# A change to a kernel

A Trainium2 kernel in raw Bass. Each change is traced through the code before it is run; then its result is given, and at the end why.

## The inputs

From the reference program:

~~~python
D_MODEL = 1024
BATCH = 1
SEQ = 256
DEPTH = 1
ATT_Q_HEADS = 8
ATT_KV_HEADS = 2
ATT_HEAD_DIM = 64
WINDOW = 128
ATT_BLOCK = 128
GLA_HEADS = 4
GLA_DK = 64
GLA_DV = 128
GLA_GATE_RANK = 16
GLA_GATE_NORMALIZER = 16.0
GLA_CHUNK = 64
N_EXPERTS = 32
TOP_K = 4
D_EXPERT = 1024
SWIGLU_LIMIT = 7.0
SWIGLU_ALPHA = 1.702
MOE_BLOCK = 128
NORM_EPS = 1e-6
ATT_WIDTH = ATT_Q_HEADS * ATT_HEAD_DIM
ATT_KV_WIDTH = ATT_KV_HEADS * ATT_HEAD_DIM
GLA_K_WIDTH = GLA_HEADS * GLA_DK
GLA_V_WIDTH = GLA_HEADS * GLA_DV
MIX_WIDTH = ATT_WIDTH + GLA_V_WIDTH
IN_SPLITS = (ATT_WIDTH, ATT_KV_WIDTH, ATT_KV_WIDTH, GLA_K_WIDTH, GLA_K_WIDTH, GLA_V_WIDTH, GLA_V_WIDTH, GLA_GATE_RANK)
IN_WIDTH = 2 * ATT_WIDTH + 2 * ATT_KV_WIDTH + 2 * GLA_K_WIDTH + 2 * GLA_V_WIDTH + GLA_GATE_RANK - ATT_WIDTH
D_FF = 2816
A_HEADS = 8
A_HEAD_DIM = 64
A_WIDTH = A_HEADS * A_HEAD_DIM
MOBA_BLOCK = 256
MOBA_TOPK = 3
Q_CHUNK = 64
G_GROUPS = 8
G_CHUNK = 128
G_WIDTH = 512
G_GROUP_DIM = G_WIDTH // G_GROUPS
def setup_inputs(seed=0):
    out = dict(first_inputs(seed))
    for name, value in second_inputs(seed + 1).items():
        if name != "x":
            out[name + "_2"] = value
    return out
def setup_inputs(seed=0):
    import zlib
    import numpy as np
    out = dict(_drawn_inputs(seed))
    spreads = {}
    factors = {'g_post_mix': 4.626,
     'g_post_ffn': 8.0,
     'g_gla_norm': 2.715,
     'sinks': 4.359,
     'b_router': 3.606,
     'b_mlp1': 7.807,
     'b_mlp2': 8.0,
     'ffn1_norm_2': 2.792,
     'mix_norm_2': 2.812,
     'gmlp_ln_g_2': 8.0,
     'gmlp_ln_b_2': 45.82,
     'gmlp_b_s_2': 3.798,
     'b_gate_2': 8.0,
     'ffn2_norm_2': 3.149}
    for name, (base, spread) in spreads.items():
        noise = np.random.default_rng([zlib.crc32(name.encode()), seed]).standard_normal(out[name].shape)
        drawn = base * np.exp(spread * noise) if base else spread * noise
        out[name] = __import__('jax').numpy.asarray(drawn.astype(out[name].dtype))
    for name, factor in factors.items():
        out[name] = (out[name] * factor).astype(out[name].dtype)
    return out
~~~

## The kernel

This version passes the check below. Parts that the changes do not touch are left out, as marked.

~~~python
from contextlib import ExitStack
import numpy as np
import concourse.bass as bass
from concourse import mybir
F32 = mybir.dt.float32
F32R = mybir.dt.float32r
BF16 = mybir.dt.bfloat16
I32 = mybir.dt.int32
U32 = mybir.dt.uint32
A = mybir.AluOpType
F = mybir.ActivationFunctionType
AX = mybir.AxisListType.X
NEG = -1.0e30
EPS = 1e-6
LIMIT = 7.0
# ... lines 16 to 19 left out
NE = 32
# ... lines 21 to 39 left out
    def hit(self, *name):
        self.n += 1
        assert self.count[name if len(name) > 1 else name[0]] == self.n, (name, self.n)
        return self.sem, 1
# ... lines 44 to 54 left out
    def hit(self, *key):
        return self.sems[self.loads[key][0]], 16
# ... lines 57 to 60 left out
MOE_LOADS = [(kind, e, k) for e in range(NE) for kind, ks in (("w1", range(8)), ("w2", W2_ORDER)) for k in ks]
# ... lines 62 to 65 left out
def ffn_units(n):
    first = [("gate", 0), ("up", 0), ("gate", 1), ("up", 1)]
    first += [("down", 0), ("gate", 2)] if n == 1 else [("gate", 2), ("down", 0)]
    first += [("up", 2), ("down", 1)]
    for f in range(3, 22):
        first += [("gate", f), ("up", f), ("down", f - 1)]
# ... lines 72 to 80 left out
POOL_UNITS = ((1, "gate", 0), (2, "down", 0),
              ("q", 2), ("k", 3), ("g", 3, 1), ("g", 5, 0), ("zu", 2), ("zu", 3))
def ffn_loads(n):
    return [(f"ffn{n}_w_{w}", s, (n, w, 2 * s), (n, w, 2 * s + 1)) for s in range(11) for w in ("gate", "up", "down")]
# ... lines 85 to 90 left out
def build(nc, I, out):
    with ExitStack() as ctx:
# ... lines 93 to 105 left out
        def sig(name, *names):
            return Sig(sem(name), list(names))
# ... lines 108 to 111 left out
        bank = [ctx.enter_context(nc.psum_tensor(f"bank{i}", [128, 512], F32)) for i in range(8)]
        P = RING * SLOT
        Q = P + 136
        SC = Q + 4032
# ... lines 116 to 132 left out
        ident = at("ident", Q + 512, [128])
# ... lines 134 to 156 left out
        pos = at("pos", Q + 3968, [2, 32])
# ... lines 158 to 185 left out
        xb = at("xb", SC + 2048, [3, 2, 1024], BF16)
# ... lines 187 to 195 left out
        b1 = at("b1", SC + 1024, [2048], BF16)[0:96]
# ... lines 197 to 207 left out
        R = SC + 15360
# ... lines 209 to 220 left out
        sel = at("sel", R + 880, [32], BF16)[0:96]
# ... lines 222 to 224 left out
        SGT = at("SGT", SC + 6656, [2, 256])
        glu, sg, lin = [at(n, SC + 7296 + 512 * i, [512]) for i, n in enumerate(("glu", "sg", "lin"))]
        aT = at("aT", SC + 8832, [4, 128])
        ysb = at("ysb", SC + 9344, [2, 512])
        X = SC + 10368
        iotx = at("iotx", X, [128])
        Sx = at("Sx", X + 128, [2, 32], BF16)
        SGx = at("SGx", X + 160, [2, 128])
# ... lines 233 to 243 left out
        UG, UL, Y, M = bank[0], bank[1], bank[6], bank[7]
# ... lines 245 to 276 left out
        rs2 = rsb.unsqueeze(1).to_broadcast([128, 2, 256])
# ... lines 278 to 280 left out
            return rr[:, 16 * t + i:16 * t + i + 1]
        def junk2(t, i):
            return tmp2[:, t, 512 * i:512 * i + 512]
        GAIN = {"ffn1": 0, "mix": 8, "ffn2": 16}
        NORMS = ("ffn1", "mix", "ffn2")
        def pkg(norm, k):
            return pk2[:, GAIN[norm] + k:GAIN[norm] + k + 1]
        def unit_src(key):
            (name, s, _, _), i = HALF[key]
            return slot[ring.slot(name, s)][:, 1024 * i:1024 * i + 1024]
        d_pk, d_x, d_wup, d_b2, d_pk2, d_ws, d_ln, d_bs, d_fn = [
            sem(n) for n in ("d_pk", "d_x", "d_wup", "d_b2", "d_pk2", "d_ws", "d_ln", "d_bs", "d_fn")]
        d_b1 = [sem("d_b1_0"), sem("d_b1_1")]
        d_out = {tc: sem(f"d_out{tc[0]}{tc[1]}") for tc in BY_TOKEN}
        xT_p = sig("xT_p", *range(4))
        ada_p = sig("ada_p", *[(q, kt) for q in range(3) for kt in range(8)])
        mod_p = sig("mod_p", *range(3))
        win_p = sig("win_p", *WIN)
        qk_p = sig("qk_p", *range(8))
        turn_p = sig("turn_p", *[(c, h) for c in range(8) for h in range(2)])
        pv_p = sig("pv_p", *range(8))
        gla_p = sig("gla_p", "ga", "gl", "bT", "klt", "gt1_0", "gt1_1", "AT", "kv", "oo",
                    ("norm", 0), ("norm", 1), "brow")
        OUT_ORDER = [(0, 0), (1, 0), (2, 0), (3, 0), (0, 1), (1, 1), (4, 0), (5, 0), (6, 0), (7, 0), (2, 1), (3, 1),
                     (4, 1), (5, 1), (6, 1), (7, 1)]
        out_p = sig("out_p", *OUT_ORDER)
# ... lines 307 to 313 stand in the diff
        scat_p = sig("scat_p", *range(NE // 2 - 1), *[(t, d) for t in range(2) for d in range(2)])
        late_p = sig("late_p", "gT", "b2", ("gt2", 0), ("gt2", 1))
        turned_p = sig("turned_p", *[(n, b) for n in NORMS for b in (0, 1, 2, 3, "spread")])
        unit_p = sig("unit_p", *range(len(UNIT_KEYS)))
        end_p = sig("end_p", *[(w, tc) for w, order in (("ffn1", BY_COLUMN), ("wo", BY_COLUMN), ("ffn2", BY_TOKEN))
                               for tc in order[:3]])
        spat_p = sig("spat_p", 0, 1)
        const_v = sig("const_v", "eps", "ones", "onesv", "onesb", "four", "sel")
        start_v = sig("start_v", "add", "rec", "mul", "cs", ("xs", 0), ("xs", 1))
        mrow_v = sig("mrow_v", *range(3))
        mod_v = sig("mod_v", 0, "gm1", 1, 2)
        h1_v = sig("h1_v", 2, 3, 6, 7)
        hl_v = sig("hl_v", 0, 1)
        wl_v = sig("wl_v", *[(j, c) for j in SPLIT for c in range(2)])
        val_v = sig("val_v", "av", "gv")
        max_v = sig("max_v", "nsink", *[(n, c) for c in range(4) for n in ("max", "snm", "dif")])
        sm_v = sig("sm_v", *[(n, c) for c in range(4) for n in ("sum", "rec", "p")])
        PT_v = sig("PT_v", *range(8))
        pvl_v = sig("pvl_v", *range(8))
        gate_v = sig("gate_v", "z", "min", "g", "bT", "d2", "d1", "dec")
        gt1_v = sig("gt1_v", "gain", "diag")
        AT_v = sig("AT_v", *[(x, p) for x in range(2) for p in range(2)])
        sg_v = sig("sg_v", *[(n, i) for i in range(2) for n in ("add", "rec", "gf")])
        wol_v = sig("wol_v", *range(8))
        St_v = sig("St_v", *[(hp, n) for hp in range(2) for n in range(3)])
# ... lines 339 to 342 left out
        route_v = sig("route_v", "zb", ("part", 0), ("lb", 0), ("lg", 0), ("max", 0), ("idx", 0), ("eq", 0), ("hot", 0),
                      ("lb", 1), ("lg", 1), ("max", 1), ("idx", 1), ("eq", 1), ("hot", 1), ("part", 1, 0), "pos", "S",
                      "cnt", ("part", 1, 1), ("lo", 1, 0), ("lo", 1, 1))
        gates_v = sig("gates_v", "sub", "sum", "rec", "mul", ("m4", 0), ("m4", 1), "G")
        xTm_v = sig("xTm_v", "first", *range(NE))
        xT_v = sig("xT_v", "first", *range(NE))
        glu_v = sig("glu_v", *[(n, e) for e in range(NE) for n in ("glu", "lin", "s0", "a0", "s1", "a1")])
        ys_v = sig("ys_v", *range(NE))
# ... lines 351 to 371 left out
        spat_v = sig("spat_v", *[(n, i) for i in range(2) for n in ("add", "mul", "lo")])
# ... lines 373 to 394 left out
        sg_s = sig("sg_s", *range(NE))
        aT_s = sig("aT_s", *[(e, i) for e in range(NE) for i in range(2)])
        ys_s = sig("ys_s", *range(NE))
        SGT_s = sig("SGT_s", *range(NE // 2))
        gt2_s = sig("gt2_s", 0, 1)
        accq_s = sig("accq_s", *[(t, i) for t in range(2) for i in range(2)])
        fac_s = sig("fac_s", *[("ffn1", k) for k in ("ln", "exp")])
        facm_s = sig("facm_s", *[(t, k) for t in range(2) for k in ("ln", "exp")])
        nh_s = sig("nh_s", *[(n, k) for n in NORMS for k in range(8)])
        nsq_s = sig("nsq_s", *[(n, t) for n in NORMS for t in range(2)])
        rsb_s = sig("rsb_s", *NORMS)
        hi_s = sig("hi_s", *UNIT_KEYS)
        ffn_s = sig("ffn_s", *[(n, w, f) for n in (1, 2) for f in range(22) for w in ("sig", "ah")])
        gel_s = sig("gel_s", *[(x, n) for x in "uv" for n in ("sq", "sig")])
        zv_s = sig("zv_s", 0, 1)
        ex2_s = sig("ex2_s", *[(c, h) for c in range(4) for h in range(2)])
        sig_s = sig("sig_s", *range(8))
        mh_s = sig("mh_s", *range(8))
        spat_s = sig("spat_s", 0, 1)
        fin_s = sig("fin_s", "q0", "q10", ("ln", 0), ("exp", 0), "q11", "out0", ("ln", 1), ("exp", 1), "out1")
        const_g = sig("const_g", "ident0", "ident", "identb", "mask0", "mask1", "mask2", "mask", "tri0", "tri1",
                      "tri2", "tri", "stri0", "stri", "iota", "qz", "ATz", "iotx")
        gla_g = sig("gla_g", "kl", "km", "qm", ("qe", 0), ("qe", 1))
        AT_g = sig("AT_g", *[(x, p) for x in range(2) for p in range(2)])
        b1_g = sig("b1_g", ("r", 0), ("r", 1), ("s", 0), ("s", 1))
        part_g = sig("part_g", ("lo", 0), "end")
        posx_g = sig("posx_g", *range(NE))
        S_g = sig("S_g", *range(1, NE))
        SG_g = sig("SG_g", *range(NE))
        lo_g = sig("lo_g", *[key for key in UNIT_KEYS if key in POOL_UNITS])
# ... lines 425 to 431 stand in the diff
        def keep(pe, n, bk):
            for _ in range(n):
                pe.matmul(bk[:, 0:128], ident, ident, start=True, stop=True)
        def half(x):
            return slice(64 * x, 64 * x + 64)
        pair = [(bank[0], bank[1]), (bank[2], bank[3])]
        def pe_first(pe):
            def ada(q, k0, k1):
                bk = bank[4] if q == 0 else bank[5]
                if k0 == 0 and q < 2:
                    pe.wait_ge(*(start_v("cs") if q == 0 else kq_s("qT", 1)))
                for kt in range(k0, k1):
                    pe.wait_ge(*ring("ada", q, kt))
                    w = slot[ring.slot("ada", q, kt)]
                    for j in range(4):
                        mm = pe.matmul(bk[32 * j:32 * j + 32, :], cs[:, kt, :], w[:, 512 * j:512 * j + 512],
                                       start=(kt == 0), stop=(kt == 7), skip_group_check=True,
                                       tile_position=(0, 32 * j))
                    mm.then_inc(*ada_p.hit(q, kt))
                    if q == 0 and kt >= 5:
                        keep(pe, kt - 3, bank[6])
            def mod_cols(q, bk):
                pe.wait_ge(*mrow_v(q))
                for i in range(4):
                    mm = pe.transpose(bk[:, 128 * i:128 * i + 128], Mrow[:, 128 * i:128 * i + 128], ident)
                mm.then_inc(*mod_p.hit(q))
# ... lines 458 to 486 left out
            def qk(c):
# ... lines 488 to 491 left out
                for bk in pair[c % 2]:
                    pe.matmul(bk[:, 0:384], identb, mask, start=True, stop=False, skip_group_check=True)
# ... lines 494 to 497 left out
                for x, bk in enumerate(pair[c % 2]):
                    pe.matmul(bk[:, 0:128], qT[half(x), c, 0:128], kT[half(x), 0:128], start=False, stop=True,
                              skip_group_check=True)
                for x, bk in enumerate(pair[c % 2]):
                    mm = pe.matmul(bk[:, 128:384], qT[half(x), c, 128:256], kT[half(x), :], start=False, stop=True,
                                   skip_group_check=True)
                mm.then_inc(*qk_p.hit(c))
            def turn(c):
                pe.wait_ge(*sm_v("p", c))
                for x, bk in enumerate(pair[c % 2]):
                    for i in range(3):
                        mm = pe.transpose(bk[:, 128 * i:128 * i + 128], Pb[c % 2][:, x, 128 * i:128 * i + 128], ident)
                    mm.then_inc(*turn_p.hit(c, x))
            def values(c):
# ... lines 512 to 516 left out
                for t in range(2):
                    for x in range(2):
                        for kb in range(t + 1):
                            mm = pe.matmul(bk[half(x), 128 * t:128 * t + 128], av[:, kb, half(x)],
                                           PT[:, x, 128 * (t + kb):128 * (t + kb) + 128], start=(kb == 0),
                                           stop=(kb == t), skip_group_check=True, tile_position=(0, 64 * x))
# ... lines 523 to 530 left out
            pe.wait_ge(*const_g("ident"))
            for b in range(4):
                for k in range(2):
                    for t in range(2):
                        if b == 0 and k == 0:
                            pe.wait_ge(*start_v("xs", t))
                        mm = pe.transpose(bank[b][:, 256 * k + 128 * t:256 * k + 128 * t + 128],
                                          xs[:, t, 128 * (2 * b + k):128 * (2 * b + k) + 128], ident)
# ... lines 539 to 560 left out
            for kt in range(8):
                j = kt % 4
                mm = pe.matmul(bank[6][32 * j:32 * j + 32, 0:256], wga[:, kt, :], h1T[:, kt, :], start=(kt < 4),
                               stop=(kt >= 4), skip_group_check=True, tile_position=(0, 32 * j))
# ... lines 565 to 595 left out
            for t in range(2):
                for hp in range(2):
                    mm = pe.transpose(bank[6][:, 128 * (2 * t + hp):128 * (2 * t + hp) + 128],
                                      E2[:, hp, 128 * t:128 * t + 128], ident)
# ... lines 600 to 613 left out
            for hp in range(2):
                for n in range(4):
                    for x in range(2):
                        mm = pe.matmul(bank[x][half(n % 2), 64 * (2 * hp + n // 2):64 * (2 * hp + n // 2) + 64],
                                       E1n[half(x), hp, 64 * n:64 * n + 64], E1[half(x), hp, 64 * n:64 * n + 64],
                                       start=True, stop=True, skip_group_check=True)
# ... lines 620 to 631 left out
            for hp in range(2):
                for n in range(3):
                    for x in range(2):
                        mm = pe.matmul(kvb[n % 2][half(x), 128 * (2 * hp + n // 2):128 * (2 * hp + n // 2) + 128],
                                       klt[half(n % 2), n // 2, hp, half(x)],
                                       gv[half(n % 2), n // 2, 128 * (2 * hp + x):128 * (2 * hp + x) + 128],
                                       start=True, stop=True, skip_group_check=True)
# ... lines 639 to 646 left out
            for h in range(4):
                for t in range(2):
                    o = bank[2 + h // 2][:, 256 * (h % 2) + 128 * t:256 * (h % 2) + 128 * t + 128]
                    mm = pe.matmul(o, gv[:, t, 128 * h:128 * h + 128], AT[:, h % 2, 2 * (h // 2) + t, :], start=True,
                                   stop=False, skip_group_check=True)
                    for n in (2 * t, 2 * t + 1):
                        if n:
                            mm = pe.matmul(o[:, 64 * (n % 2):64 * (n % 2) + 64], St[:, h // 2, n - 1, :],
                                           qe[:, h % 2, h // 2, 64 * n:64 * n + 64], start=False, stop=True,
                                           skip_group_check=True)
# ... lines 657 to 683 left out
            def transposed(t, i):
# ... lines 685 to 687 left out
                for k in range(4):
                    kt = 4 * i + k
                    mm = pe.transpose(tb[t][i][:, 128 * k:128 * k + 128], x1[:, t, 128 * kt:128 * kt + 128], ident)
                mm.then_inc(*x1T_p.hit(t, i))
            def clear(t):
                for d in range(2):
                    pe.matmul(bank[2 + 2 * t + d][:, :], zb[0:32, :],
                              identb[0:32].unsqueeze(1).to_broadcast([32, 4, 128]), start=True, stop=True,
                              skip_group_check=True)
            def route(t):
                if t == 0:
                    pe.wait_ge(*rterm_v("wrg"))
                for kt in range(8):
# ... lines 701 to 703 left out
                    mm = pe.matmul(bank[t][32 * j:32 * j + 32, 0:128], wrg[:, kt, :],
                                   x1T[:, kt, 128 * t:128 * t + 128], start=(kt < 4), stop=(kt >= 4),
                                   skip_group_check=True, tile_position=(0, 32 * j))
# ... lines 707 to 748 left out
        def x_again(q):
            q.wait_ge(xstep, 4 + len(XSTEPS))
# ... lines 751 to 753 left out
        def x_again_pool(g):
            g.wait_ge(xstep, 4 + len(XSTEPS))
# ... lines 756 to 771 left out
        def pe_moe(pe):
            x_registers(pe, "pe")
            def bias(e):
                if e == 0:
                    pe.wait_ge(*const_v("sel"))
# ... lines 777 to 781 left out
                for Ub, o in ((UG, 0), (UL, 1)):
                    for j in range(2):
                        pe.matmul(Ub[half(j), :], sel[:, e:e + 1].to_broadcast([96, 64]),
                                  b1[:, 1024 * j + o:1024 * j + 1024:2], start=True, stop=False,
                                  skip_group_check=True, tile_position=(0, 64 * j))
            def gather_part(e, B, k0, k1):
# ... lines 788 to 790 left out
                for n, (kt, p, t) in enumerate(todo):
# ... lines 792 to 796 left out
                    mm = pe.matmul(B[:, 64 * (kt - k0):64 * (kt - k0) + 64], xb[:, p, t, 128 * kt:128 * kt + 128],
                                   Sb[e % 2][:, t, :], start=(n == 0), stop=(n == len(todo) - 1),
                                   skip_group_check=True)
                return mm
            def gather(e):
                if e == 0:
                    pe.wait_ge(*part_s("hi", 1))
                    pe.wait_ge(*route_v("S"))
                    gather_part(0, M, 0, 4).then_inc(*gath_p.hit("first"))
                    pe.wait_ge(*route_v("cnt"))
                    gather_part(0, Y, 4, 8).then_inc(*gath_p.hit(0))
# ... lines 808 to 810 left out
                    pe.wait_ge(*late_v("gT"))
                else:
                    pe.wait_ge(*xTm_v(e - 1))
                gather_part(e, M, 0, 8).then_inc(*gath_p.hit(e))
            def gates(p):
                pe.wait_ge(*SG_g(2 * p + 1))
                pe.wait_ge(*ys_s(2 * p))
                pe.wait_ge(*ys_v(2 * p))
                for x in range(2):
                    for t in range(2):
                        mm = pe.transpose(Y[:, 256 * x + 128 * t:256 * x + 128 * t + 128],
                                          SG[:, t, 64 * x:64 * x + 128], ident)
                mm.then_inc(*sg_p.hit(p))
            def gemm1(e):
                if e:
                    bias(e)
                for kt in range(8):
                    if e == 0 and kt == 0:
                        pe.wait_ge(*xT_v("first"))
                    elif kt == (0 if e else 4):
                        pe.wait_ge(*xT_v(e))
                    pe.wait_ge(*ring("w1", e, kt))
                    w = slot[ring.slot("w1", e, kt)]
                    for Ub, o in ((UG, 0), (UL, 1)):
                        for j in range(2):
# ... lines 836 to 841 stand in the diff
                pe.wait_ge(*xTm_v(SPARE))
                for j in range(4):
                    mm = pe.matmul(M[32 * j:32 * j + 32, 0:128], Gt[:, j // 2, :], ident, start=True, stop=True,
                                   skip_group_check=True, tile_position=(0, 32 * j))
                mm.then_inc(*late_p.hit("gT"))
                pe.wait_ge(d_b2, 64)
                pe.wait_ge(*late_v("gT"))
                for j in range(4):
                    r = slice(32 * j, 32 * j + 32)
                    mm = pe.matmul(acc[j // 2][j % 2][:, :], gT[r, :], b2[r, :], start=False, stop=True,
                                   skip_group_check=True, tile_position=(32 * j, 0))
                mm.then_inc(*late_p.hit("b2"))
            def scatter(p):
                pe.wait_ge(*SGT_s(p))
                pe.wait_ge(*ys_s(2 * p + 1))
                pe.wait_ge(*ys_v(2 * p + 1))
                for t in range(2):
                    for d in range(2):
                        mm = pe.matmul(acc[t][d][:, :], SGT[:, d, 128 * t:128 * t + 128], ysb[:, d, :], start=False,
                                       stop=True, skip_group_check=True)
                        if p == NE // 2 - 1:
                            mm.then_inc(*scat_p.hit(t, d))
                if p < NE // 2 - 1:
                    mm.then_inc(*scat_p.hit(p))
            def gemm2(e):
                for i, Ub in enumerate((UG, UL)):
                    if e == SPARE + 2:
                        pe.wait_ge(*gt2_s(i))
                    pe.wait_ge(*glu_v(f"a{i}", e))
                    for c in (2 * i, 2 * i + 1):
                        mm = pe.transpose(Ub[:, 128 * (c % 2):128 * (c % 2) + 128],
                                          lin[:, 256 * i + c % 2:256 * i + 256:2], ident)
                    mm.then_inc(*aT_p.hit(e, i))
                if e % 2:
                    pe.wait_ge(*SGT_s(e // 2))
                elif e:
                    pe.wait_ge(*ys_s(e - 1))
                    pe.wait_ge(*ys_v(e - 1))
                for n, f in enumerate((0, 1, 4, 5, 2, 3, 6, 7)):
                    j, c = divmod(f, 4)
                    if n % 4 == 0:
                        pe.wait_ge(*aT_s(e, n // 4))
                    if f % 2 == 0:
                        pe.wait_ge(*ring("w2", e, f // 2))
                    w = two(slot[ring.slot("w2", e, f // 2)])
                    for d in range(2):
                        r = half(d ^ e % 2)
                        mm = pe.matmul(Y[r, :], aT[:, c, half(j)], w[:, f % 2, 512 * d:512 * d + 512],
                                       start=(n == 0), stop=(n == 7), skip_group_check=True,
                                       tile_position=(0, r.start))
# ... lines 892 to 911 stand in the diff
                        mm = pe.matmul(Y[32 * j:32 * j + 32, :], xTx[:, kt, :],
                                       slot[ring.slot("w1", e, kt)][:, 512 * j:512 * j + 512], start=False,
                                       stop=(kt == 7), skip_group_check=True, tile_position=(0, 32 * j))
                mm.then_inc(xstep, 1)
            def x_down(e):
                pe.wait_ge(xstep, XS["turn"])
                for c in range(2):
                    mm = pe.transpose(Y[:, 128 * c:128 * c + 128], lx[:, c:256:2], ident)
                mm.then_inc(xstep, 1)
                pe.wait_ge(xstep, XS["down"])
                for f in range(8):
                    j, c = divmod(f, 2)
                    if c == 0:
                        pe.wait_ge(*ring("w2", e, j))
                    for d in range(4):
                        mm = pe.matmul(M[32 * d:32 * d + 32, 0:256], aTx[:, c, 32 * j:32 * j + 32],
                                       two(slot[ring.slot("w2", e, j)])[:, c, 256 * d:256 * d + 256],
                                       start=(f == 0), stop=(f == 7), skip_group_check=True,
                                       tile_position=(0, 32 * d))
                mm.then_inc(xstep, 1)
                for h in range(2):
                    pe.wait_ge(xstep, XS[f"scat{h}"])
                    for t in range(2):
                        for d in (h, h + 2):
                            mm = pe.matmul(acc[t][d // 2][:, 256 * (d % 2):256 * (d % 2) + 256],
                                           SGTx[32 * d:32 * d + 32, 128 * t:128 * t + 128],
                                           yx[32 * d:32 * d + 32, :], start=False, stop=True, skip_group_check=True,
                                           tile_position=(32 * d, 0))
# ... lines 940 to 974 left out
            gather(0)
            x_count(pe, "pe", 0)
            for e in range(NE):
# ... lines 978 to 984 left out
                if e + 1 < NE:
                    gather(e + 1)
                if e % 2:
                    gates(e // 2)
                if e + 1 < NE:
                    x_count(pe, "pe", e + 1)
                if e == SPARE + 2:
                    pe.wait_ge(*late_v("diag"))
                    for i, Ub in enumerate((UG, UL)):
                        pe.wait_ge(*glu_v(("glu", "lin")[i], e))
# ... lines 995 to 997 left out
            scatter(NE // 2 - 1)
# ... lines 999 to 1003 left out
        def ffn_jobs(n):
            jobs = [("gate", 0), ("up", 0), "spread", ("gate", 1), ("after", 0), ("up", 1), ("after", 1)]
            if n == 2:
                jobs[2:4] = [("gate", 1), "spread"]
            jobs += [("down", 0), ("gate", 2)] if n == 1 else [("gate", 2), ("down", 0)]
            jobs += [("up", 2), ("after", 2), ("down", 1)]
            for f in range(3, 22):
                jobs += [("gate", f), ("up", f), ("after", f), ("down", f - 1)]
# ... lines 1012 to 1015 left out
        def pe_second(pe):
# ... lines 1017 to 1036 left out
            def rows(key, bks, h, l, k, first, last, order=BY_TOKEN, low=None, end=None):
                wh_, wl_ = split_done(key), None
                for t, c in order:
                    tt, cc = slice(128 * t, 128 * t + 128), slice(512 * c, 512 * c + 512)
                    o = bks[2 * t + c][:, :]
                    pe.matmul(o, h[:, k, tt], wh_[:, cc], start=first, stop=False, skip_group_check=True)
                    if wl_ is None:
                        wl_ = split_done(key, low=True)
                    pe.matmul(o, h[:, k, tt], wl_[:, cc], start=False, stop=False, skip_group_check=True)
                    if low and (t, c) == order[0]:
                        pe.wait_ge(*low)
                    mm = pe.matmul(o, l[:, k, tt], wh_[:, cc], start=False, stop=last, skip_group_check=True)
# ... lines 1049 to 1051 left out
            def turned_by_tile(norm, bks, new_x, free):
                for c, t, b in [(c, t, 2 * c + i) for c in range(2) for t in range(2) for i in range(2)]:
# ... lines 1054 to 1058 left out
                    for kt in (2 * b, 2 * b + 1):
                        o = 256 * (kt % 2) + 128 * t
                        mm = pe.transpose(bks[b][:, o:o + 128], x1[:, t, 128 * kt:128 * kt + 128], ident)
                    if t == 1:
                        mm.then_inc(*turned_p.hit(norm, b))
            def turned(norm, bks, new_x, free):
                for b in range(4):
                    for sg_ in free[b]:
                        pe.wait_ge(*sg_)
                    for k in range(4):
# ... lines 1069 to 1071 left out
                        mm = pe.transpose(bks[b][:, 128 * k:128 * k + 128], x1[:, t, 128 * kt:128 * kt + 128], ident)
# ... lines 1073 to 1079 left out
            def ffn(n, spread_bank, spread_free, gu_free, down_free, order):
                norm = f"ffn{n}"
                for job in ffn_jobs(n):
# ... lines 1083 to 1089 left out
                    if w == "gate":
# ... lines 1091 to 1093 left out
                    elif w == "up":
# ... lines 1095 to 1102 left out
            pe.wait_ge(*ys_s(NE - 1))
            pe.wait_ge(*ys_v(NE - 1))
            keep(pe, 8, bank[6])
            turned_by_tile("ffn1", (bank[6], bank[7], bank[0], bank[1]), lambda t, c: x2_v("x", t, c),
                   ([], [SGT_s(NE // 2 - 1)], [aT_s(NE - 1, 0)], [aT_s(NE - 1, 1)]))
# ... lines 1108 to 1128 left out
            def qk(c):
# ... lines 1130 to 1138 left out
                for bk in bks:
                    pe.matmul(bk[:, 0:384], identb, mask, start=True, stop=False, skip_group_check=True)
                pe.wait_ge(*kq_v(c))
                for t in range(2):
                    for x, bk in enumerate(bks):
                        mm = pe.matmul(bk[:, 128 * t:128 + 256 * t], kq[half(x), c, 1, 128 * t:128 * t + 128],
                                       kq[half(x), c, 0, 0:128 + 128 * t], start=False, stop=True,
                                       skip_group_check=True)
                mm.then_inc(*qk_p.hit(4 + c))
            def turn(c):
                pe.wait_ge(*sm2_v("p", c))
                for x, bk in enumerate(two_sets(c)):
                    for i in range(3):
                        mm = pe.transpose(bk[:, 128 * i:128 * i + 128], Pb2[c % 2][:, x, 128 * i:128 * i + 128], ident)
                    mm.then_inc(*turn_p.hit(4 + c, x))
            def values(c):
# ... lines 1155 to 1159 left out
                for t in range(2):
                    for x in range(2):
                        for kb in range(t + 1):
                            mm = pe.matmul(bk[half(x), 128 * t:128 * t + 128],
                                           vt[:, kb, 128 * c + 64 * x:128 * c + 64 * x + 64],
                                           PT2[:, x, 128 * (t + kb):128 * (t + kb) + 128], start=(kb == 0),
                                           stop=(kb == t), skip_group_check=True, tile_position=(0, 64 * x))
                mm.then_inc(*pv_p.hit(4 + c))
            def spatial(i):
                pe.wait_ge(*kq_v(2 + i))
                for y in range(2):
                    for t in range(2):
                        if y == 0 and i == 0:
                            pe.wait_ge(*mix_g("nx", t))
                        for x in range(2):
                            g_ = 4 * i + 2 * y + x
                            mm = pe.matmul(bank[4 + i][half(x), 256 * y + 128 * t:256 * y + 128 * t + 128],
                                           vn[:, t, 64 * g_:64 * g_ + 64], wsT[:, g_, :], start=True, stop=True,
                                           skip_group_check=True, tile_position=(0, 64 * x))
# ... lines 1179 to 1218 left out
        def dve_first(v):
# ... lines 1220 to 1223 left out
            v.wait_ge(*const_g("ident"))
            v.tensor_reduce(four, ident.rearrange("p (j i) -> p i j", j=4), AX, A.add).then_inc(*const_v.hit("four"))
            v.wait_ge(*const_v("four"))
            v.tensor_copy(sel, four[0:96]).then_inc(*const_v.hit("sel"))
            v.wait_ge(*start_s("exp"))
            v.tensor_scalar(csil, csil, 1.0, None, A.add).then_inc(*start_v.hit("add"))
# ... lines 1230 to 1232 left out
            v.tensor_tensor(csil, csil, pkc("c"), A.mult).then_inc(*start_v.hit("mul"))
            v.wait_ge(*start_v("mul"))
            v.tensor_copy(cs, csil.unsqueeze(2).to_broadcast([128, 8, 32])).then_inc(*start_v.hit("cs"))
# ... lines 1236 to 1277 left out
            def highest(c):
# ... lines 1279 to 1284 left out
                ns = nsink.rearrange("p (h c) -> p c h", h=2)[:, c, :].unsqueeze(2).to_broadcast([128, 2, 2])
# ... lines 1286 to 1332 left out
            v.tensor_tensor(chunks(z), chunks(bT)[:, :, 63:64].to_broadcast([128, 8, 64]), chunks(bT),
                            A.subtract).then_inc(*gate_v.hit("d2"))
            v.tensor_tensor(chunks(d1), chunks(bT), chunks(bT)[:, :, 31:32].to_broadcast([128, 8, 64]),
# ... lines 1336 to 1352 left out
            v.tensor_tensor(diag1, ident.unsqueeze(1).to_broadcast([128, 8, 128]),
                            gpost.unsqueeze(2).to_broadcast([128, 8, 128]), A.mult).then_inc(*gt1_v.hit("diag"))
# ... lines 1355 to 1371 left out
                v.tensor_scalar(rso[:, c], rso[:, c], 1.0, None, A.add).then_inc(*sg_v.hit("add", j))
# ... lines 1373 to 1420 left out
            v.tensor_tensor(wrg, wr, gm2.unsqueeze(2).to_broadcast([128, 8, 32]),
                            A.mult).then_inc(*rterm_v.hit("wrg"))
            v.tensor_tensor(shw, wr, modT[:, 24:32].unsqueeze(2).to_broadcast([128, 8, 32]),
# ... lines 1424 to 1466 left out
            def part(t, c, *name):
                v.wait_ge(*part_s("hi", t))
                v.scalar_tensor_tensor(tmp1[:, t, c], x1[:, t, c], ss[:, 14 + t:15 + t], xb[:, 0, t, c], A.mult,
                                       A.subtract).then_inc(*route_v.hit("part", *name))
            def part_low(i):
                c = slice(512 * i, 512 * i + 512)
                v.wait_ge(*part_s("mid", 1, i))
                v.tensor_tensor(xb[:, 2, 1, c], tmp1[:, 1, c], xb[:, 1, 1, c],
# ... lines 1475 to 1483 left out
            def chosen(t):
                io = iota[:, 0:32].unsqueeze(1).to_broadcast([128, 4, 32])
                v.wait_ge(*route_v("idx", t))
                v.wait_ge(*const_g("iota"))
                v.scalar_tensor_tensor(m4[:, t], i8[:, t, 0:4].unsqueeze(2).to_broadcast([128, 4, 32]), 1.0, io,
# ... lines 1489 to 1509 left out
            v.scalar_tensor_tensor(pos, bank[6][:, 0:64].rearrange("p (t n) -> p t n", t=2), 1.0, mkb, A.add,
                                   A.mult).then_inc(*route_v.hit("pos"))
            v.wait_ge(*route_v("pos"))
            v.tensor_tensor(Sb[0], iota64.unsqueeze(1).to_broadcast([128, 2, 64]),
                            pos[:, :, 0:1].to_broadcast([128, 2, 64]), A.is_equal).then_inc(*route_v.hit("S"))
# ... lines 1515 to 1518 left out
        def dve_moe(v):
            x_registers(v, "dve")
            def scaled(name, e, B, k0, k1):
# ... lines 1522 to 1524 left out
                v.tensor_tensor(x, m, gm2[:, k0:k1].unsqueeze(2).to_broadcast([128, n, 64]),
                                A.mult).then_inc(*xTm_v.hit(name))
                v.wait_ge(*xTm_v(name))
                v.tensor_tensor(x, x, modT[:, 24 + k0:24 + k1].unsqueeze(2).to_broadcast([128, n, 64]),
                                A.add).then_inc(*xT_v.hit(name))
            scaled("first", 0, M, 0, 4)
            scaled(0, 0, Y, 4, 8)
            v.tensor_tensor(g4, v8[:, :, 0:4], v8[:, :, 0:1].to_broadcast([128, 2, 4]),
# ... lines 1533 to 1538 left out
            v.tensor_tensor(g4, g4, gsum.unsqueeze(2).to_broadcast([128, 2, 4]), A.mult).then_inc(*gates_v.hit("mul"))
            v.wait_ge(*gates_v("mul"))
            for t in range(2):
                v.tensor_tensor(m4[:, t], m4[:, t], g4[:, t, :].unsqueeze(2).to_broadcast([128, 4, 32]),
                                A.mult).then_inc(*gates_v.hit("m4", t))
            v.wait_ge(*gates_v("m4", 1))
            v.tensor_reduce(Gt, m4.rearrange("p t k n -> p t n k"), AX, A.add).then_inc(*gates_v.hit("G"))
            def x_pass(e):
                m = M[:, 0:256].rearrange("p (k s) -> p k s", k=8)
                v.wait_ge(xstep, XS["mul"])
                v.tensor_tensor(xTx, m, gm2.unsqueeze(2).to_broadcast([128, 8, 32]), A.mult).then_inc(xstep, 1)
                v.wait_ge(xstep, XS["add"])
                v.tensor_tensor(xTx, xTx, modT[:, 24:32].unsqueeze(2).to_broadcast([128, 8, 32]),
                                A.add).then_inc(xstep, 1)
                v.wait_ge(xstep, XS["SGT"])
                v.tensor_copy(SGTx, M[:, 256:512]).then_inc(xstep, 1)
                v.wait_ge(xstep, XS["glu"])
                v.tensor_scalar(gx, Y[:, 0:512:2], LIMIT, None, A.min).then_inc(xstep, 1)
                v.wait_ge(xstep, XS["lin"])
                v.tensor_scalar(lx, Y[:, 1:512:2], LIMIT, -LIMIT, A.min, A.max).then_inc(xstep, 1)
                v.wait_ge(xstep, XS["s"])
                v.scalar_tensor_tensor(lx, lx, 1.0, gx, A.add, A.mult).then_inc(xstep, 1)
                v.wait_ge(xstep, XS["a"])
                v.tensor_tensor(lx, lx, sx, A.mult).then_inc(xstep, 1)
            def extra(e):
                with v.While(x_more(v, "dve")):
                    x_pass(e)
                    x_end(v, "dve")
            v.wait_ge(*route_v("cnt"))
# ... lines 1568 to 1575 stand in the diff
                v.wait_ge(*glu_v("lin", e))
                for i in range(2):
                    h = slice(256 * i, 256 * i + 256)
                    v.scalar_tensor_tensor(lin[:, h], lin[:, h], 1.0, glu[:, h], A.add,
                                           A.mult).then_inc(*glu_v.hit(f"s{i}", e))
                    if i == 0:
                        v.wait_ge(*sg_s(e))
                    v.wait_ge(*glu_v(f"s{i}", e))
                    v.tensor_tensor(lin[:, h], lin[:, h], sg[:, h], A.mult).then_inc(*glu_v.hit(f"a{i}", e))
                if e == SPARE:
                    v.wait_ge(*late_p("gT"))
                    v.tensor_copy(gT, M[:, 0:128]).then_inc(*late_v.hit("gT"))
                if e + 1 < NE:
                    scaled(e + 1, e + 1, M, 0, 8)
                if e == SPARE + 2:
                    v.wait_ge(*late_p("b2"))
                    v.tensor_tensor(gpost, modT[:, 40:48], pkc("g_post_ffn"), A.mult).then_inc(*late_v.hit("gain"))
                    v.wait_ge(*late_v("gain"))
                    v.tensor_tensor(diag2, ident.unsqueeze(1).to_broadcast([128, 8, 128]),
                                    gpost.unsqueeze(2).to_broadcast([128, 8, 128]),
                                    A.mult).then_inc(*late_v.hit("diag"))
                v.wait_ge(*w2_p(e, W2_ORDER[-1]))
                if e > 1:
                    v.wait_ge(*scat_p(e // 2 - 1))
                r = half(1 ^ e % 2)
                v.tensor_copy(ysb[r, 1, :], Y[r, :]).then_inc(*ys_v.hit(e))
        def dve_second(v):
# ... lines 1603 to 1649 left out
            def turned(norm, bks):
# ... lines 1651 to 1663 left out
                for t in range(2):
                    if norm != "ffn1":
                        v.wait_ge(*rstd_v(norm, "f2", t))
                    v.tensor_scalar(dg[t], ident, RS(t, 5), None, A.mult).then_inc(*dg_v.hit(norm, t))
            def ffn(n):
                def after(f):
# ... lines 1670 to 1673 left out
                    v.wait_ge(*unit_p(U[n, "up", f]))
# ... lines 1675 to 1805 left out
            def spatial(i):
                m = gm[:, 512 * i:512 * i + 512]
                b4 = bsb[:, 2 * i:2 * i + 2, :].unsqueeze(2).to_broadcast([128, 2, 2, 128])
# ... lines 1809 to 1814 left out
                v.tensor_tensor(m, m, zuT[:, 2 * i:2 * i + 2, :].rearrange("p c n -> p (c n)"),
                                A.mult).then_inc(*spat_v.hit("mul", i))
# ... lines 1817 to 1907 left out
        def act_first(s):
# ... lines 1909 to 1970 left out
            s.activation(gaT, bank[6][:, 0:256], F.Identity, bias=ident[:, 16:17]).then_inc(*gate_s.hit("ga"))
# ... lines 1972 to 2008 left out
            def bias_high(i):
                s.wait_ge(d_b1[i], 16)
                s.activation(b1[0:32, 1024 * i:1024 * i + 1024], bh[i], F.Copy).then_inc(*b1_s.hit("hi", i))
            def bias_mid(i):
# ... lines 2013 to 2019 left out
                s.activation(b1[32:64, 1024 * i:1024 * i + 1024], bm, F.Copy).then_inc(*b1_s.hit("mid", i))
            def bias_low(i):
                s.wait_ge(*b1_g("s", i))
                s.activation(b1[64:96, 1024 * i:1024 * i + 1024], bh[i], F.Copy).then_inc(*b1_s.hit("lo", i))
# ... lines 2024 to 2097 left out
            def part_high(t):
                s.wait_ge(*res_s("rs2", t))
                s.activation(xb[:, 0, t], x1[:, t, :], F.Copy, scale=ss[:, 14 + t:15 + t]).then_inc(*part_s.hit("hi", t))
# ... lines 2101 to 2106 left out
            s.activation(xb[:, 1, 0], tmp1[:, 0, :], F.Copy).then_inc(*part_s.hit("mid", 0))
# ... lines 2108 to 2112 left out
            for i in range(2):
                c = slice(512 * i, 512 * i + 512)
                s.wait_ge(*route_v("part", 1, i))
                s.activation(xb[:, 1, 1, c], tmp1[:, 1, c], F.Copy).then_inc(*part_s.hit("mid", 1, i))
# ... lines 2117 to 2119 left out
        def act_moe(s):
            x_registers(s, "act")
            def x_pass(e):
# ... lines 2123 to 2125 left out
                s.activation(aTx, Y[:, 0:256].rearrange("p (c n) -> p c n", c=2), F.Copy).then_inc(xstep, 1)
                s.wait_ge(xstep, XS["y"])
                s.activation(yx, M[:, 0:256], F.Copy).then_inc(xstep, 1)
# ... lines 2129 to 2133 left out
            for e in range(NE):
                x_count(s, "act", e)
                extra(e)
                s.wait_ge(*glu_v("glu", e))
                s.activation(sg, glu, F.Sigmoid, scale=ALPHA).then_inc(*sg_s.hit(e))
                if e % 2:
# ... lines 2140 to 2142 left out
                    s.activation(SGT, Y[:, :].rearrange("p (x n) -> p x n", x=2), F.Copy).then_inc(*SGT_s.hit(e // 2))
                if e == SPARE + 2:
                    for i, Ub in enumerate((UG, UL)):
                        s.wait_ge(*late_p("gt2", i))
                        s.activation(gt2b[:, 512 * i:512 * i + 512], Ub[:, :], F.Copy).then_inc(*gt2_s.hit(i))
                if e == NE - 1:
                    s.preload_act_table_set("natural_log_exp_and_others")
                for i, Ub in enumerate((UG, UL)):
# ... lines 2151 to 2153 left out
                if e < NE - 1:
                    rows_out(s, e)
        def rows_out(s, e):
# ... lines 2157 to 2160 left out
            s.activation(ysb[r, 0, :], Y[r, :], F.Copy).then_inc(*ys_s.hit(e))
        def act_second(s):
            made = 0
            def highs(n):
                nonlocal made
                for key in UNIT_KEYS[made:n]:
# ... lines 2167 to 2174 left out
                    else:
                        s.wait_ge(*w1_p(NE - 1, 7))
# ... lines 2177 to 2224 left out
            rows_out(s, NE - 1)
# ... lines 2226 to 2275 left out
            def spatial(i):
                s.wait_ge(*spat_v("mul", i))
# ... lines 2278 to 2350 left out
        def pool_first(g_):
            g_.memset(ident, 0.0).then_inc(*const_g.hit("ident0"))
            g_.wait_ge(*const_g("ident0"))
            g_.affine_select(out=ident, in_=ident, pattern=[[-1, 128]], compare_op=A.not_equal, fill=1.0, base=0,
                             channel_multiplier=1).then_inc(*const_g.hit("ident"))
            g_.wait_ge(*const_g("ident"))
            g_.tensor_copy(identb, ident).then_inc(*const_g.hit("identb"))
# ... lines 2358 to 2389 left out
            def bias_rest(i):
                g_.wait_ge(*(AT_g(1, 1) if i else gla_g("qe", 1)))
                g_.wait_ge(*b1_s("hi", i))
                g_.tensor_tensor(bh[i], bh[i], b1[0:32, 1024 * i:1024 * i + 1024],
# ... lines 2394 to 2414 left out
            g_.tensor_tensor(xb[:, 2, 0], tmp1[:, 0, :], xb[:, 1, 0], A.subtract).then_inc(*part_g.hit("lo", 0))
        def pool_moe(g_):
# ... lines 2417 to 2421 left out
            def x_pass(e):
                g_.wait_ge(xstep, XS["pos"])
                g_.tensor_scalar(posx, posx, -32.0, None, A.add).then_inc(xstep, 1)
                for t in range(2):
                    g_.wait_ge(xstep, XS[f"S{t}"])
                    g_.tensor_scalar(Sx[:, t, :], iotx[:, 0:32], posx[:, t:t + 1], None, A.is_equal).then_inc(xstep, 1)
                for t in range(2):
                    g_.wait_ge(xstep, XS[f"SG{t}"])
                    g_.tensor_scalar(SGx[:, t, :], iotx, posx[:, t:t + 1], Gt[:, t, e:e + 1], A.is_equal,
# ... lines 2431 to 2437 left out
            g_.wait_ge(*route_v("pos"))
            for e in range(NE):
                if e:
                    g_.wait_ge(*posx_g(e - 1))
                g_.tensor_scalar(posx, pos[:, :, e], -32.0, None, A.add).then_inc(*posx_g.hit(e))
# ... lines 2443 to 2446 left out
                for t in range(2):
                    for o in (64,) if e % 2 else (0, 128):
                        i = g_.tensor_scalar(SG[:, t, o:o + 64], iota64, pos[:, t, e:e + 1], Gt[:, t, e:e + 1],
                                             A.is_equal, A.mult)
                i.then_inc(*SG_g.hit(e))
                if e + 1 < NE:
                    if e:
                        g_.wait_ge(*gath_p(e - 1))
                    for t in range(2):
                        i = g_.tensor_scalar(Sb[(e + 1) % 2][:, t, :], iota64, pos[:, t, e + 1:e + 2], None,
# ... lines 2457 to 2545 left out
        def sp_moe(sp):
# ... lines 2547 to 2549 left out
            for i, (kind, e, k) in enumerate(MOE_LOADS):
# ... lines 2551 to 2554 left out
                else:
                    kind0, e0, k0 = MOE_LOADS[i - 16]
                    sp.wait_ge(*(w1_p if kind0 == "w1" else w2_p)(e0, k0))
# ... lines 2558 to 2569 left out
        def sp_second(sp):
            last_moe = {MOE_SLOTS[i % 16]: load for i, load in enumerate(MOE_LOADS)}
            for i, (name, s, first, last) in enumerate(LOADS2):
                if i < 6:
                    kind, e, k = last_moe[SLOTS2[i]]
                    sp.wait_ge(*(w1_p if kind == "w1" else w2_p)(e, k))
# ... lines 2576 to 2624 left out
        def _(pe):
# ... lines 2626 to 2630 left out
            for e in range(NE):
                extra_passes(e)
            nc.switch_bb("pe_done", parent=last)
def lay_out(I):
# ... lines 2635 to 2665 left out
    for n in (1, 2):
        for k in ("gate", "up"):
# ... lines 2668 to 2699 left out
~~~

## The check

Each version is built for the chip and then run in the instruction-level simulator with its race detector on. The run must end, and the outputs must be finite and agree with the reference within bounds. A version can fail by a data race, a semaphore race, a deadlock, NaN or inf, wrong values, a read of memory that it has not written, or a refusal by the build. The simulator fills memory that was never written with NaN and refuses most reads of bytes that still belong to an earlier tile. The race detector takes semaphore waits and drains, with what follows from them, as order. Queue order serves between TensorE's matmuls and transposes, except in the row-tile case below; on another engine it does not order a compute instruction's write after an earlier compute instruction's read, whatever the distance. It also counts as data races, when nothing orders them, two engines on one PSUM bank and 32-partition quadrant, reads included; two matmuls from different row tiles of one tiling mode into one bank and quadrant; and two Pool instructions in which different Q7 cores both read or both write the same 16 partitions, the cores being counted from each operand's start partition. A wait on an engine's compute instruction covers its earlier compute instructions. Most reads of SBUF or PSUM bytes last written under another tensor's name are refused, padding included.

## Change 1, to the kernel above

~~~diff
--- before.py
+++ after.py
@@ -307,7 +307,7 @@
         x1T_p = sig("x1T_p", *[(t, i) for t in range(2) for i in range(2)])
         route_p = sig("route_p", ("rt", 0), ("lg", 0), ("rt", 1), ("lg", 1), "cnt")
         gath_p = sig("gath_p", "first", *range(NE))
-        w1_p = sig("w1_p", *[(e, k) for e in range(NE) for k in range(8)])
+        w1_p = sig("w1_p", *[(e, k) for e in range(NE) for k in (*range(7), "gate", 7)])
         w2_p = sig("w2_p", *[(e, k) for e in range(NE) for k in W2_ORDER])
         aT_p = sig("aT_p", *[(e, i) for e in range(NE) for i in range(2)])
         sg_p = sig("sg_p", *range(NE // 2))
@@ -425,7 +425,7 @@
         mix_g = sig("mix_g", "ws", "mask", ("g", 0), ("nx", 0), ("g", 1), ("nx", 1),
                     ("y", 0), ("y", 1))
         xstep, xturn = sem("xstep"), sem("xturn")
-        XSTEPS = ("pos", "S0", "S1", "SG0", "SG1", "gather", "mul", "add", "SGT", "up", "glu", "sig", "lin", "s", "a",
+        XSTEPS = ("pos", "S0", "S1", "SG0", "SG1", "gather", "mul", "add", "up", "SGT", "glu", "sig", "lin", "s", "a",
                   "turn", "aT", "down", "y", "scat0", "scat1")
         XS = {n: 4 + i for i, n in enumerate(XSTEPS)}
         assert len(POOL_UNITS) == len([k for k in UNIT_KEYS if k in POOL_UNITS])
@@ -836,6 +836,8 @@
                             mm = pe.matmul(Ub[half(j), :], xT[e % 2][:, kt, :], w[:, 1024 * j + o:1024 * j + 1024:2],
                                            start=False, stop=(kt == 7), skip_group_check=True,
                                            tile_position=(0, 64 * j))
+                        if kt == 7 and o == 0:
+                            mm.then_inc(*w1_p.hit(e, "gate"))
                     mm.then_inc(*w1_p.hit(e, kt))
             def add_bias2():
                 pe.wait_ge(*gates_v("G"))
@@ -892,20 +894,20 @@
                     if f % 2:
                         mm.then_inc(*w2_p.hit(e, f // 2))
             def x_up(e):
+                for j in range(4):
+                    pe.matmul(Y[32 * j:32 * j + 32, :], sel[:, e:e + 1].to_broadcast([96, 32]),
+                              b1[:, 512 * j:512 * j + 512], start=True, stop=False, skip_group_check=True,
+                              tile_position=(0, 32 * j))
                 pe.wait_ge(xstep, XS["gather"])
                 for kt in range(8):
                     for n in range(6):
                         t, p = divmod(n, 3)
-                        pe.matmul(M[:, 32 * kt:32 * kt + 32], xb[:, p, t, 128 * kt:128 * kt + 128], Sx[:, t, :],
-                                  start=(n == 0), stop=(n == 5), skip_group_check=True)
+                        mm = pe.matmul(M[:, 32 * kt:32 * kt + 32], xb[:, p, t, 128 * kt:128 * kt + 128], Sx[:, t, :],
+                                       start=(n == 0), stop=(n == 5), skip_group_check=True)
+                mm.then_inc(xstep, 1)
                 for t in range(2):
-                    mm = pe.transpose(M[:, 256 + 128 * t:256 + 128 * t + 128], SGx[:, t, :], ident)
-                mm.then_inc(xstep, 1)
+                    pe.transpose(M[:, 256 + 128 * t:256 + 128 * t + 128], SGx[:, t, :], ident)
                 pe.wait_ge(xstep, XS["up"])
-                for j in range(4):
-                    pe.matmul(Y[32 * j:32 * j + 32, :], sel[:, e:e + 1].to_broadcast([96, 32]),
-                              b1[:, 512 * j:512 * j + 512], start=True, stop=False, skip_group_check=True,
-                              tile_position=(0, 32 * j))
                 for kt in range(8):
                     pe.wait_ge(*ring("w1", e, kt))
                     for j in range(4):
@@ -1568,8 +1570,9 @@
             for e in range(NE):
                 x_count(v, "dve", e)
                 extra(e)
+                v.wait_ge(*w1_p(e, "gate"))
+                v.tensor_scalar(glu, UG[:, :], LIMIT, None, A.min).then_inc(*glu_v.hit("glu", e))
                 v.wait_ge(*w1_p(e, 7))
-                v.tensor_scalar(glu, UG[:, :], LIMIT, None, A.min).then_inc(*glu_v.hit("glu", e))
                 if e:
                     v.wait_ge(*aT_p(e - 1, 1))
                 v.tensor_scalar(lin, UL[:, :], LIMIT, -LIMIT, A.min, A.max).then_inc(*glu_v.hit("lin", e))
~~~

### Trace

1. Hunks in order.
   - `w1_p` gets one more name per expert, `(e, "gate")`, placed before `(e, 7)`.
   - `XSTEPS` swaps "SGT" and "up", which renumbers two values of `xstep`.
   - `gemm1` adds an increment after the last UG matmul of kt 7 (bank 0).
   - `x_up` moves the bias matmuls on Y (bank 6) ahead of the "gather" wait, puts the `xstep` increment on the last gather matmul into M (bank 7), and leaves the two SGx transposes into M[:, 256:512] without an increment.
   - The DVE reads UG after the "gate" signal, and UL after `(e, 7)`.

2. Names of `w1_p`. `hit` asserts `self.count[...] == self.n`. For expert 0 the hits are (0,0) to (0,6) = 1 to 7. At kt 7 the loop over `Ub, o` starts with o = 0; after j = 1 the gate increment gives (0,"gate") = 8. The o = 1 matmuls then rebind `mm`, and (0,7) = 9. Expert 1 runs 10 to 18, expert 31 ends at 288. The list order `(*range(7), "gate", 7)` agrees, and no instruction gets two increments. SP and ACT waits such as `w1_p(NE - 1, 7)` use names, so they move with the list. The largest value rises from 256 to 288, and the Trainium skill does not say that this is too much.

3. Is the early read of UG a bank conflict? When (e,"gate") arrives, the matmuls still to come in `gemm1` are the two into UL, which is bank 1. Matmuls complete in program order, so the gate signal covers every UG matmul of expert e. What PE writes to UG next is `transpose(Ub[...])` in `gemm2`, behind `pe.wait_ge(*glu_v("a0", e))`, and a0 follows "glu" on the DVE through waits. The diag work at SPARE + 2 waits for `glu_v("glu", e)` and `glu_v("lin", e)`. The DVE reads bank 0 while PE writes bank 1, which is allowed.

4. Can the earlier write of SBUF `glu` overtake old readers? ACT's sigmoid of e-1 is covered by `v.wait_ge(*sg_s(e))` in the previous trip. The DVE's own last reader of `glu` is s1(e-1), and `v.wait_ge(*glu_v(f"s{i}", e))` with i = 1 waited for it. `lin` keeps its wait on `aT_p(e - 1, 1)`. The main-path edit closes.

5. The new numbers of `xstep`: pos 4, S0 5, S1 6, SG0 7, SG1 8, gather 9, mul 10, add 11, up 12, SGT 13, glu 14. PE waits for 9 and increments to 10 on the gather matmul; the DVE does mul (11) and add (12); PE waits for 12, runs the up matmuls and increments to 13; the DVE's SGT waits for 13 and gives 14; glu waits for 14. DVE program order is mul, add, SGT, glu, and PE order is gather then up, so there is no cycle. Each value has one incrementer in turn, and the number of increments is unchanged. No deadlock or semaphore race comes from this chain.

6. Does SGT still see its data? `v.tensor_copy(SGTx, M[:, 256:512])` waits for 13, raised by the last up matmul. That matmul follows the transposes on PE and completes after them. The values are in place.

7. What runs beside the transposes? The gather matmul raises `xstep` to 10. PE then goes straight on to `pe.transpose(M[:, 256 + 128 * t:...], SGx[:, t, :], ident)` for t = 0, 1. The DVE is released by `v.wait_ge(xstep, XS["mul"])`, value 10, and reads `m = M[:, 0:256]...` in its `tensor_tensor`. Both touch bank 7 on all four quadrants, PE writing and the DVE reading. Nothing orders the transposes before or after that read: PE's next wait is for 12, behind the transposes, and the DVE has none. Disjoint columns do not help, since the PSUM page of the Trainium skill makes the hazard one of bank and quadrant. In the old code the increment sat on the last transpose, so the read came after both.

8. Second place: the bias matmuls on Y. They write all of bank 6 with `start=True` before any wait inside `x_up`. Formerly the wait for 9 stood in front, and it rests on "pos" at 4. The code that raises `xstep` to 4 is left out; the offset 4 suggests an arrival from each engine, but that cannot be read. For e ≥ 1, Y holds the output of `gemm2(e - 1)`, read by `s.activation(ysb[r, 0, :], Y[r, :], ...)` and by the DVE's `v.tensor_copy(ysb[r, 1, :], Y[r, :])`. No printed wait of PE on `ys_s(e - 1)` and `ys_v(e - 1)` precedes the extra pass; those in `gemm2(e)` and `scatter` come by their own use. A hidden line in the extra block might hold one, so this is a strong suspicion only. A later pass of the same expert is protected by `x_again`, which waits for `4 + len(XSTEPS)`.

9. Operands of the moved bias: `sel` and `b1` are constants already used by `bias(e)`, and legality is unchanged. The up matmuls accumulate with `start=False` into Y. The intervening gather matmuls start in M, a different bank, so Y's written bits survive.

10. Is the extra pass reached? It stands under `v.While(x_more(v, "dve"))`, with posx starting at pos - 32 and dropping by 32 more, so a pass serves the experts with more than 64 rows. The mean is 256 * 4 / 32 = 32 rows. `b_router` is scaled by 3.606, which skews the choice, but the counts cannot be formed from what is printed. If no expert exceeds 64, neither fault executes and only the sound main-path edit is exercised.

11. Weighing. The main path holds, the riskiest access there being the UG read, closed by `w1_p(e, "gate")`. In any extra pass, the transposes into bank 7 are unordered with the DVE's mul read of bank 7, and the early bias on bank 6 probably races with the row copies. The first is certain by the printed lines once a pass runs. The forecast is a data race, with doubt only over whether the inputs overflow an expert.

Verdict before the run: it fails with a data race (chance of passing: 20 in 100).

### Result

The version failed with a data race.

~~~text
PsumBankConflict: PSUM bank conflict (core 0): DVE READ(bank7) and the earlier PE WRITE(bank7) both use PSUM bank 7, partitions 0-31, and nothing orders them: the earlier instruction is PE instruction #1263 and engine DVE is only synchronized with PE instructions through #1261.
Prior Instruction I-19017 :  PE Matmult out=[dt.float32@bank7_set+384:[[512, 128], [1, 128]]] in=[dt.float32@ident_66_set:[[128, 128], [1, 128]], dt.float32@SGx_187_set+128:[[256, 128], [1, 128]]] start_tensor_calc=True stop_tensor_calc=True is_transpose=True tile_size=(128, 128) tile_position=(0, 0) 
Current Instruction I-5499 : DVE TensorTensor wait:S[xstep]>=10 out=[dt.float32@xTx_190_set:[[256, 128], [1, 256]]] in=[dt.float32@bank7_set:[[512, 128], [1, 256]], dt.float32@gm2_81_set:[[8, 128], [1, 8], [0, 32]]] op=AluOpType.mult  update:S[xstep]++1
~~~

## Trying a fix

Step 7 found this: DVE's `TensorTensor`, waiting on `xstep` 10, reads bank 7 beside PE #1263, an SGx transpose; the sync reaches #1261. The transposes must follow the wait for "up". Step 8's bank 6 bias likely races too, and gets waits on Y's readers.

~~~diff
--- before.py
+++ after.py
@@ -895,4 +895,8 @@
                         mm.then_inc(*w2_p.hit(e, f // 2))
             def x_up(e):
+                pe.wait_ge(*xTm_v(e))
+                if e:
+                    pe.wait_ge(*ys_s(e - 1))
+                    pe.wait_ge(*ys_v(e - 1))
                 for j in range(4):
                     pe.matmul(Y[32 * j:32 * j + 32, :], sel[:, e:e + 1].to_broadcast([96, 32]),
@@ -906,7 +910,7 @@
                                        start=(n == 0), stop=(n == 5), skip_group_check=True)
                 mm.then_inc(xstep, 1)
+                pe.wait_ge(xstep, XS["up"])
                 for t in range(2):
                     pe.transpose(M[:, 256 + 128 * t:256 + 128 * t + 128], SGx[:, t, :], ident)
-                pe.wait_ge(xstep, XS["up"])
                 for kt in range(8):
                     pe.wait_ge(*ring("w1", e, kt))
~~~

The wait for 12 covers the DVE's mul, so the transposes write bank 7 after its read; the last up matmul raises 13 behind them, before SGT reads. The bias now follows the row copies of e - 1, or for expert 0 the scaled read of Y. The DVE and ACT issue those before their extra pass, so no cycle appears. The left-out placement of PE's extra pass is the remaining doubt. Chance of passing: 87 in 100.

The patched version passed the check.

The pass bears out the order now given to bank 7; the patched version was not run on a chip. It cures the fault and gives up the overlap of the transposes with the multiply and add. "The transposes must follow the wait for "up"" is too strong: completing before `xstep` reaches 10 also serves. The bias race is a guess at left-out lines, and no run tested its three waits alone. For e ≥ 1, `xTm_v(e)` adds nothing to `ys_v(e - 1)`.

## Why change 1 failed

The rule that decides is that two engines may not use one PSUM bank and quadrant without order, columns notwithstanding; the check states it, as does the PSUM page of the Trainium skill. Before the change the increment sat on the second transpose, so the multiply started after both.

A chip would be harmed when the accesses overlap: that page reports `PSUM_COLLISION` and wrong data for colliding reads. This kernel itself was not run on a chip.

The trace in hindsight. The forecast was right, and step 7 decided it. The values of step 5 (gather 9, mul 10, up 12, SGT 13, glu 14) and of step 2 (9 per expert, 288 in all) recount correctly.

The result settles the doubt of step 10: the DVE multiply of an extra pass was reached. Step 8 rested on left-out lines, namely what raises `xstep` to 4 and whether PE waits for the copies out of Y. The message names bank 7, not bank 6. The patched version keeps the early bias behind printed waits on Y's readers; the early bias without them, but with the transposes ordered, was not run, so that race stays unproven.

To carry over. When a semaphore increment moves to an earlier matmul, list what the same engine still writes after it, and compare those PSUM banks and quadrants, not the columns, with what the released engine reads.
